# A change to a kernel

A Trainium2 kernel in raw Bass. Each change is traced through the code before it is run; then its result is given, and at the end why.

## The inputs

From the reference program:

~~~python
D_MODEL = 1024
BATCH = 1
SEQ = 512
DEPTH = 2
N_CONV_LAYERS = DEPTH // 2
N_ATTN_LAYERS = DEPTH - N_CONV_LAYERS
CONV_WIDTH = 31
HEAD_DIM = 64
N_Q_HEADS = D_MODEL // HEAD_DIM
N_KV_HEADS = 4
GQA_GROUP = N_Q_HEADS // N_KV_HEADS
WINDOW = 128
ROPE_THETA = 10000.0
N_EXPERTS = 16
N_GROUPS = 4
EXPERTS_PER_GROUP = N_EXPERTS // N_GROUPS
TOP_K = 2
D_EXPERT = D_MODEL // 2
EXPERT_BLOCK = 256
LN_EPS = 1e-5
NEG_INF = -1e30
DEEPNORM_ALPHA = (2.0 * DEPTH) ** 0.25
DEEPNORM_BETA = (8.0 * DEPTH) ** -0.25
kernel_name = "yoco_conformer_swa_sink_grouped_moe"
_drawn_inputs = setup_inputs
def setup_inputs(seed: int = 0) -> dict:
    key = jax.random.key(seed)
    ks = iter(jax.random.split(key, 32))
    f32 = jnp.float32
    def nrm(shape, scale):
        return jax.random.normal(next(ks), shape, f32) * scale
    D, E, F = D_MODEL, N_EXPERTS, D_EXPERT
    nA, nB = N_CONV_LAYERS, N_ATTN_LAYERS
    kvd = N_KV_HEADS * HEAD_DIM
    inp = {}
    inp['x'] = jax.random.normal(next(ks), (BATCH, SEQ, D), f32)
    inp['positions'] = jnp.broadcast_to(jnp.arange(SEQ, dtype=jnp.int32), (BATCH, SEQ))
    inp['conv_w1'] = nrm((nA, D, 2 * D), D ** -0.5)
    inp['conv_b1'] = nrm((nA, 2 * D), 0.02)
    inp['conv_dw'] = nrm((nA, CONV_WIDTH, D), CONV_WIDTH ** -0.5)
    inp['conv_dwb'] = nrm((nA, D), 0.02)
    inp['conv_ln_g'] = 1.0 + nrm((nA, D), 0.02)
    inp['conv_ln_b'] = nrm((nA, D), 0.02)
    inp['conv_w2'] = nrm((nA, D, D), D ** -0.5 * DEEPNORM_BETA)
    inp['conv_b2'] = nrm((nA, D), 0.02)
    inp['kv_w'] = jnp.concatenate([nrm((D, kvd), D ** -0.5),
                                   nrm((D, kvd), D ** -0.5 * DEEPNORM_BETA)], axis=1)
    inp['kv_b'] = nrm((2 * kvd,), 0.02)
    inp['attn_wq'] = nrm((nB, D, N_Q_HEADS * HEAD_DIM), D ** -0.5)
    inp['attn_bq'] = nrm((nB, N_Q_HEADS * HEAD_DIM), 0.02)
    inp['attn_sinks'] = nrm((nB, N_Q_HEADS), 1.0)
    inp['attn_wo'] = nrm((nB, N_Q_HEADS * HEAD_DIM, D), D ** -0.5 * DEEPNORM_BETA)
    inp['attn_bo'] = nrm((nB, D), 0.02)
    inp['router_w'] = nrm((D, E), D ** -0.5)
    inp['router_b'] = nrm((E,), 0.01)
    inp['moe_w_gate'] = nrm((DEPTH, E, D, F), D ** -0.5)
    inp['moe_w_up'] = nrm((DEPTH, E, D, F), D ** -0.5)
    inp['moe_w_down'] = nrm((DEPTH, E, F, D), F ** -0.5 * DEEPNORM_BETA)
    inp['ln_g'] = 1.0 + nrm((DEPTH, 2, D), 0.02)
    inp['ln_b'] = nrm((DEPTH, 2, D), 0.02)
    return inp
def setup_inputs(seed=0):
    import zlib
    import numpy as np
    out = dict(_drawn_inputs(seed))
    spreads = {}
    factors = {'conv_b1': 3.088,
     'conv_ln_g': 2.805,
     'conv_ln_b': 4.327,
     'kv_b': 3.937,
     'attn_bq': 44.364,
     'attn_sinks': 8.0}
    for name, (base, spread) in spreads.items():
        noise = np.random.default_rng([zlib.crc32(name.encode()), seed]).standard_normal(out[name].shape)
        drawn = base * np.exp(spread * noise) if base else spread * noise
        out[name] = __import__('jax').numpy.asarray(drawn.astype(out[name].dtype))
    for name, factor in factors.items():
        out[name] = (out[name] * factor).astype(out[name].dtype)
    return out
~~~

## The kernel

This version passes the check below. Parts that the changes do not touch are left out, as marked.

~~~python
import math
from contextlib import ExitStack
import concourse.bass as bass
from concourse import mybir
F32 = mybir.dt.float32
BF16 = mybir.dt.bfloat16
I32 = mybir.dt.int32
U32 = mybir.dt.uint32
ALU = mybir.AluOpType
ACT = mybir.ActivationFunctionType
AX = mybir.AxisListType
P = 128
D = 1024
S = 512
T = S // P
KD = D // P
CW = 31
HD = 64
HH = HD // 2
NQ = D // HD
NKV = 4
GQ = NQ // NKV
KVD = NKV * HD
E = 16
# ... lines 25 to 28 left out
CAP = 64
# ... lines 30 to 46 left out
def two_pi_parts():
    parts, rest = [], TWO_PI
    for bits in (6, 15, 24):
        part = math.floor(rest * 2.0 ** bits) / 2.0 ** bits
        parts.append(part)
        rest -= part
    return parts + [rest]
MAGIC = 1.5 * 2 ** 23
def trunk(nc, x_in, positions, conv_w1, conv_b1, conv_dw, conv_dwb, conv_ln_g, conv_ln_b,
# ... lines 56 to 63 left out
    with ExitStack() as ctx:
# ... lines 65 to 155 left out
        kr = view(2048, NKV, 2, HD)
        tq = [view(2560 + i * 256, 256) for i in range(2)]
        kT = view(3072, NKV, S)
# ... lines 159 to 162 left out
        oT = [view(11264 + i * D, KD, P) for i in range(2)]
# ... lines 164 to 174 left out
        yg = [[[slots[pair[t // 2]][:, (2 * (t % 2) + j) * D:(2 * (t % 2) + j + 1) * D] for j in range(2)]
               for t in range(T)] for pair in yg_slots]
# ... lines 177 to 193 left out
        ps = ctx.enter_context(nc.psum_tensor("ps", [P, 8, 512], F32))
# ... lines 195 to 277 left out
        s_firstx = sem("s_firstx")
        s_xp = sem("s_xp")
        s_diag = sem("s_diag")
        s_sum = sem("s_sum")
        s_rope = sem("s_rope")
        s_sin = sem("s_sin")
        s_ropeT = sem("s_ropeT")
        s_wkv = sem("s_wkv")
        s_wq = [sem(f"s_wq{i}") for i in range(2)]
        s_wo = [sem(f"s_wo{i}") for i in range(2)]
        bank_full = [sem(f"bank_full{i}") for i in range(3)]
        bank_read = [sem(f"bank_read{i}") for i in range(3)]
        s_kr = sem("s_kr")
        s_qr = sem("s_qr")
        s_S = sem("s_S")
        s_ss = sem("s_ss")
        s_negm = sem("s_negm")
        s_ex = sem("s_ex")
        s_pn = sem("s_pn")
        s_PTt = sem("s_PTt")
        s_PT = sem("s_PT")
        s_O = sem("s_O")
        s_oT = sem("s_oT")
        s_xb = sem("s_xb")
        s_out = sem("s_out")
        block = ctx.enter_context(nc.Block())
        w1_src = conv_w1[0].rearrange("(p k) (h n) -> p k h n", k=KD, h=2)
        w2_src = conv_w2[0].rearrange("(j p) n -> p j n", p=P)
        kv_src = kv_w.rearrange("(p k) n -> p k n", k=KD)
        wq_src = attn_wq[0].rearrange("(p k) n -> p k n", k=KD)
        wo_src = attn_wo[0].rearrange("(k p) n -> p k n", p=P)
        gate_src = moe_w_gate.rearrange("l e (p k) f -> p (l e) (k f)", k=KD)
        up_src = moe_w_up.rearrange("l e (p k) f -> p (l e) (k f)", k=KD)
# ... lines 311 to 325 stand in the diff
                pe.wait_ge(bank_read[bank - 5], n - 1)
        def full(eng, u):
            bank, n = place[u]
            eng.wait_ge(bank_full[bank - 5], n)
            return bank
        def taken(eng, u):
            bank, n = place[u]
            eng.wait_ge(bank_read[bank - 5], n)
        DWG = SHIFTS * (KD - DVE_TILES)
        wdw = wring[:, 0, 0:ROUNDS * DWG * GRP].rearrange("p (r g n) -> p r g n", r=ROUNDS, g=DWG)
        FIT = KD * F // REPW
        def shifted(c, q):
            slot_of, at = divmod(SHIFTS * (c - DVE_TILES) + q, FIT)
            return wring[:, 1 + slot_of, at * REPW:(at + 1) * REPW]
        def replicate(eng, c, shifts):
            eng.wait_ge(s_glu, c + 1)
            for s in shifts:
                for q in range(SHIFTS):
                    eng.dma_start(shifted(c, q)[s * GRP:(s + 1) * GRP, :],
                                  hpad[q * GRP:(q + 1) * GRP, c, s:s + REPW]).then_inc(s_rep[c - DVE_TILES], 16)
        def slot(i, *dims):
            v = wring[:, i, :]
            if len(dims) == 1:
                return v.rearrange("p (k n) -> p k n", k=dims[0])
            return v.rearrange("p (k h n) -> p k h n", k=dims[0], h=dims[1])
        def in_register(eng, reg, value):
            if isinstance(value, int):
                return value
            eng.reg_mov(reg, value)
            return eng.snap(reg, min_val=0, max_val=1 << 16)
        @block.sync
        def _(sp):
            def conv_in(c, n):
                at = P * (c % 2)
                for h in range(2):
                    sp.dma_start(slot(c // 2, KD, 2)[:, :, h, at:at + P * n],
# ... lines 362 to 367 left out
            for i in range(2):
                sp.dma_start(slot(4 + i, 4), w2_src[:, 4 * i:4 * i + 4, :]).then_inc(s_w2[i], 16)
            def weights(l, m):
                e, kind = divmod(m, 3)
                r = ring_order[l][m % RING]
                if kind == 2:
                    sp.dma_start(slots[r].rearrange("p (h n) -> p h n", h=2), down_src[:, E * l + e, :, :]
                                 ).then_inc(s_ring[r], 16)
                else:
                    sp.dma_start(slots[r], (gate_src, up_src)[kind][:, E * l + e, :]).then_inc(s_ring[r], 16)
            def consumed(l, m):
                e, kind = divmod(m, 3)
                sp.wait_ge(s_dn if kind == 2 else s_gud, E * l + e + 1)
# ... lines 381 to 398 left out
            sp.dma_start(slot(0, KD), kv_src).then_inc(s_wkv, 16)
            consumed(0, 3 * E - 7)
            sp.dma_start(slot(1, KD), wq_src[:, :, 0:512]).then_inc(s_wq[0], 16)
            consumed(0, 3 * E - 6)
            sp.dma_start(slot(2, KD), wq_src[:, :, 512:1024]).then_inc(s_wq[1], 16)
            sp.wait_ge(s_yg[T - 1], 32)
            consumed(0, 3 * E - 5)
            sp.dma_start(slot(3, KD), wo_src[:, :, 0:512]).then_inc(s_wo[0], 16)
            consumed(0, 3 * E - 2)
            sp.dma_start(slot(4, KD), wo_src[:, :, 512:1024]).then_inc(s_wo[1], 16)
            consumed(0, 3 * E - 1)
            weights(1, 0)
            full(sp, ("KV", T - 1))
            weights(1, 1)
            full(sp, ("Q0", T - 1))
            weights(1, 2)
            full(sp, ("Q1", T - 1))
            weights(1, 3)
            full(sp, ("W0", T - 1))
            weights(1, 4)
            full(sp, ("W1", T - 1))
# ... lines 420 to 429 left out
        def _(pe):
# ... lines 431 to 457 left out
            for c in range(KD):
# ... lines 459 to 463 left out
                w = slot(c // 2, KD, 2)
# ... lines 465 to 505 left out
            def stage_c(t):
# ... lines 507 to 512 left out
                for h in range(2):
                    for c in range(KD):
# ... lines 515 to 521 left out
                        last = pe.matmul(ps[:, 4 + h, :], hc[t % 2][:, c, :],
                                         slot(4 + c // 4, 4)[:, c % 4, h * 512:(h + 1) * 512],
# ... lines 524 to 647 left out
            def sums():
# ... lines 649 to 652 left out
                for t in range(T):
# ... lines 654 to 663 left out
                    def kept(first):
                        for i in range(2):
                            pe.wait_ge(s_yc, DEPTH * E - 1 + i)
                            for h in range(2):
                                part = slice(h * CAP, (h + 1) * CAP)
                                last = pe.matmul(halves[h], picksT[part, i, t * P:(t + 1) * P], ysb[i][part, :],
# ... lines 670 to 678 left out
            def experts(l):
                M0 = E * l
                def loaded(e, kind):
                    m = 3 * e + kind
                    r = ring_order[l][m % RING]
                    pe.wait_ge(s_ring[r], 16 * (3 * E // RING * l + m // RING + 1))
                    return slots[r].rearrange("p (k n) -> p k n", k=4 if kind == 2 else KD)
# ... lines 686 to 709 left out
                        pe.wait_ge(s_yc, e + M0)
                    down_products(4, hT[b], w, s_dn)
                def extras(e):
                    n = pe.value_load(extra[0:1, l, bass.ds(e, 1)], min_val=0, max_val=XBLK)
                    with pe.If(n > 0):
                        with pe.Fori(0, n):
                            now = pe.snap(g, min_val=1, max_val=4096)
                            pe.wait_ge(s_oxgT, now + 1)
                            quarter_products(5, (loaded(e, 0), loaded(e, 1)), s_ogate)
                            pe.wait_ge(s_oh, now)
                            pe.transpose(ps[:, 3, P:2 * P], ident[:, :], ident[:, :])
                            for c in range(2):
                                tr = pe.transpose(ps[:, 3, 2 * c * XROWS:2 * (c + 1) * XROWS], hhx[:, c::2],
                                                  ident[upper_half, upper_half])
                            tr.then_inc(s_oht, 1)
                            pe.wait_ge(s_ohTc, now)
                            w = loaded(e, 2)
                            pe.wait_ge(s_oyc, now)
                            quarter_down(7, w, s_od)
                            pe.reg_add(g, g, 1)
                for e in range(E):
                    if l == 1 and 8 <= e < 10:
                        turn_picks(e - 8)
                    stage_g(e, e % 2)
                    if e:
                        stage_h(e - 1, 1 - e % 2)
                    stage_u(e, e % 2)
                    if e:
                        stage_y(e - 1, 1 - e % 2)
                    else:
                        pe.wait_ge(s_xgT, M0 + 2)
                        pe.wait_ge(s_extra, l + 1)
                    extras(e)
# ... lines 743 to 750 stand in the diff
                    taken(pe, ("W0", t))
                    taken(pe, ("W1", t))
                elif kind in ("Xa", "Da"):
                    pe.wait_ge(s_ln, (T if kind == "Xa" else 2 * T) + t + 1)
                if kind in ("Xa", "Xb", "Da", "Db"):
                    j0 = 0 if kind[1] == "a" else 4
                    for j in range(4):
                        last = pe.transpose(ps[:, bank, j * P:(j + 1) * P], x_sb[:, t, j0 + j::KD], ident[:, :])
                elif kind in ("KV", "Q0", "Q1"):
                    taken(pe, ("Xa", t))
                    taken(pe, ("Xb", t))
                    w = {"KV": s_wkv, "Q0": s_wq[0], "Q1": s_wq[1]}[kind]
                    pe.wait_ge(w, 16)
                    at = {"KV": 0, "Q0": 1, "Q1": 2}[kind]
                    for k in range(KD):
                        last = pe.matmul(ps[:, bank, :], xTt[:, k, :], slot(at, KD)[:, k, :],
                                         start=(k == 0), stop=(k == KD - 1))
                elif kind == "KT":
                    pe.wait_ge(s_kr, t + 1)
                    for j in range(NKV):
                        last = pe.transpose(ps[:, bank, j * P:(j + 1) * P],
                                            kr[:, j, :, :].rearrange("p a b -> p (a b)"), ident[:, :])
                elif kind in ("QTa", "QTb"):
                    h = "ab".index(kind[2])
                    pe.wait_ge(s_qr, 2 * t + h + 1)
                    for j in range(4):
                        i = 8 * h + 2 * j
                        last = pe.transpose(ps[:, bank, j * P:(j + 1) * P],
                                            qr[:, i:i + 2, :].rearrange("p a b -> p (a b)"), ident[:, :])
                elif kind in ("W0", "W1"):
                    h = int(kind[1])
# ... lines 782 to 789 stand in the diff
                    last = rank_products(1, t, bank)
                else:
                    taken(pe, ("Da", t))
                    taken(pe, ("Db", t))
                    if t == T - 1:
                        pe.wait_ge(s_rwg, 2)
                    for k in range(KD):
                        last = pe.matmul(ps[:, bank, 0:E], xTt[:, k, :], (rwg if t == T - 1 else rw)[:, k, :],
                                         start=(k == 0), stop=(k == KD - 1))
                last.then_inc(bank_full[bank - 5], 1)
            def scores(t, kh):
                n = NKV * t + kh
                lo = 0 if t else P
                if kh == 0:
                    taken(pe, ("KT", t))
                    taken(pe, ("QTa", t))
                if kh == 2:
                    taken(pe, ("QTb", t))
                if n >= 1:
                    pe.wait_ge(s_ss, n)
                for j in range(2):
                    for r in range(2):
                        part = slice(r * HD, (r + 1) * HD)
                        last = pe.matmul(ps[:, r, j * 256 + lo:j * 256 + 256], qT[t % 2][part, 2 * kh + j, :],
                                         kT[part, kh, (t - 1) * P + lo:(t + 1) * P], start=True, stop=True)
                last.then_inc(s_S, 1)
            def turn(t, kh):
                n = NKV * t + kh
                pe.wait_ge(s_pn, n + 1)
                if n >= 1:
                    pe.wait_ge(s_PT, n)
                for i in range(GQ):
                    for s in range(0 if t else 1, 2):
                        last = pe.transpose(ps[:, 2 + i // 2, ((2 * i + s) % 4) * P:((2 * i + s) % 4 + 1) * P],
                                            pr[n % 2][:, i, s * P:(s + 1) * P], ident[:, :])
                last.then_inc(s_PTt, 1)
            def values(t, kh):
                n = NKV * t + kh
                pe.wait_ge(s_PT, n + 1)
                if n >= 1:
                    pe.wait_ge(s_oT, n)
                s0 = 0 if t else 1
                pt = PT.rearrange("p (r j s) n -> p r j s n", r=2, s=2)
                for s in range(s0, 2):
                    for r in range(2):
# ... lines 835 to 841 stand in the diff
                unit(u)
            for t in range(T):
                scores(t, 0)
                for kh, (early, late) in enumerate(fillers(t)):
                    for u in early:
                        unit(u)
                    if kh:
                        values(t, kh - 1)
                    for u in late:
                        unit(u)
# ... lines 852 to 860 stand in the diff
                if u[0] in "ER" and u[1] == T - 1:
                    idle(1, 8 if u[0] == "E" else 4)
            first_products(1, 24, T * KD)
            experts(1)
            sums()
        @block.vector
        def _(dve):
            done = [0]
            g = ctx.enter_context(dve.register("dve_extra"))
            r_dve = ctx.enter_context(dve.register("dve_r"))
            dve.reg_mov(g, 1)
            def own(ins):
                done[0] += 1
                ins.then_inc(s_dc, 1)
                dve.wait_ge(s_dc, done[0])
            dve.memset(dw_a.rearrange("p s c -> p (s c)"), 0.0).then_inc(s_dwzero, 1)
            for t in range(T):
                dve.wait_ge(s_x0T, t + 1)
                for h in range(2):
                    ins = dve.tensor_copy(xT[:, 4 * h:4 * h + 4, t * P:(t + 1) * P],
                                          ps[:, 2 * (t % 2) + h, :].rearrange("p (j n) -> p j n", j=4))
                ins.then_inc(s_xTd, 1)
            dve.wait_ge(s_b2, 16)
            own(dve.tensor_scalar(resrow, resrow, 1.0 / ALPHA, None, ALU.mult))
            for t in range(T):
                ins = dve.tensor_tensor(x_sb[:, t, :], x_sb[:, t, :], resrow, ALU.add)
            own(ins)
            dve.wait_ge(s_prT, 1)
            dve.tensor_copy(prmT[:, :], ps[:, 5, 0:NPRM])
            dve.tensor_copy(posT[:, :], ps[:, 5, 64:64 + T])
            dve.tensor_copy(wrep, ps[:, 5, P:P + ROUNDS * SHIFTS * (KD - DVE_TILES)])
            dve.wait_ge(s_pool0, 2)
            dve.tensor_reduce(fold, ident[:, :].rearrange("p (s j) -> p j s", s=SHIFTS), AX.X, ALU.add)
# ... lines 894 to 953 left out
            def norm_x(t, n, l, which, turned=None, pieces=1):
# ... lines 955 to 961 left out
                for i in range(pieces):
                    part = slice(i * D // pieces, (i + 1) * D // pieces)
                    dve.scalar_tensor_tensor(out=xt[:, part], in0=xt[:, part], scalar=rstd[:, n:n + 1],
                                             in1=lnrow[:, which, 1, part], op0=ALU.mult, op1=ALU.add).then_inc(s_ln, 1)
# ... lines 966 to 999 left out
            def places(l, t, bank):
                if l == 0:
                    dve.wait_ge(s_rank, t + 1)
                if t == T - 1:
                    dve.tensor_copy(cntf[:, 0, :], ps[:, bank, E:2 * E])
                taken_from = s_rankc if l == 0 else bank_read[bank - 5]
                dve.tensor_tensor(r2[:, :, :], onehot[:, :, t, :], ps[:, bank, 0:E].unsqueeze(1).to_broadcast([P, 2, E]),
                                  ALU.mult).then_inc(taken_from, 1)
                if l == 0:
                    dve.wait_ge(s_rankc, t + 1)
                else:
                    taken(dve, ("R", t))
                dve.tensor_reduce(place_f[:, :, t], r2[:, :, :], AX.X, ALU.add)
                with nc.allow_low_precision(reason="places are whole numbers below 2 ** 13"):
                    dve.tensor_reduce(place_i[:, :, t], r2[:, :, :], AX.X, ALU.add).then_inc(s_place, 1)
            def first_picks(l, t):
                if l == 0 and t == 0:
                    dve.wait_ge(s_xinit, 32)
                dve.wait_ge(s_place, T * l + t + 1)
                own(dve.tensor_scalar(firsts[:, t, :], first_rows[:, :], place_f[:, 0, t:t + 1], None, ALU.is_equal))
                dve.scalar_tensor_tensor(out=firsts[:, t, :], in0=first_rows[:, :], scalar=place_f[:, 1, t:t + 1],
                                         in1=firsts[:, t, :], op0=ALU.is_equal, op1=ALU.add).then_inc(s_first, 1)
# ... lines 1022 to 1040 left out
            for t in range(T):
                if t >= 2:
                    places(0, t - 2, 7)
                    first_picks(0, t - 2)
# ... lines 1045 to 1048 left out
                if t == T - 1:
                    def turned():
                        places(0, T - 2, 7)
# ... lines 1052 to 1055 left out
                    first_picks(0, T - 2)
# ... lines 1057 to 1065 left out
            places(0, T - 1, 7)
            first_picks(0, T - 1)
            table(0)
            def experts(l):
                M0 = E * l
                W0 = 7 * l
# ... lines 1072 to 1074 left out
                def copy_t(e, eh, b, later):
                    arrived = in_register(dve, r_dve, 16 * QUADS * (eh + W0))
# ... lines 1077 to 1123 left out
            def pick(part):
                if part == 0:
                    dve.wait_ge(s_kept, 1)
                elif part < 3:
                    for t in range(2 * part - 2, 2 * part):
# ... lines 1129 to 1132 left out
                elif part == 3:
                    own(dve.tensor_reduce(hit, hits, AX.X, ALU.add))
                    own(dve.tensor_tensor(gate_far, gate_w[:, :, :], hit, ALU.subtract))
                elif part == 4:
# ... lines 1137 to 1151 left out
                                                 op0=ALU.mult, op1=ALU.add))
                    norm_x(t, n + t, 1, 1, pieces=2 if t == T - 1 else 1)
            def combine(l, n):
                dve.wait_ge(s_xal, T * (l + 1))
                for t in range(T):
                    y0, y1 = yg[l][t]
                    dve.wait_ge(s_yg[t], 32 * (l + 1))
                    own(dve.scalar_tensor_tensor(out=x_sb[:, t, :], in0=y1, scalar=gate_w[:, 1, t:t + 1],
                                                 in1=x_sb[:, t, :], op0=ALU.mult, op1=ALU.add))
                    dve.wait_ge(s_y0g, T * l + t + 1)
                    dve.tensor_tensor(x_sb[:, t, :], x_sb[:, t, :], y0, ALU.add).then_inc(s_cmb, 1)
                    dve.wait_ge(s_cmb, T * l + t + 1)
                    norm_x(t, n + t, l, 1)
            experts(0)
            combine(0, n)
            n += T
            dve.wait_ge(s_ropeT, 1)
            dve.wait_ge(s_rows1, 16 * 2)
            def rotate(t, src, heads, dst, tmp):
                cs = cosb[:, t, :].unsqueeze(1).to_broadcast([P, heads, HH])
                sn = sinb[:, t, :].unsqueeze(1).to_broadcast([P, heads, HH])
                lo, hi = src[:, :, 0:HH], src[:, :, HH:HD]
                ta = tmp[0].rearrange("p (h d) -> p h d", h=heads)
                tb = tmp[1].rearrange("p (h d) -> p h d", h=heads)
                dve.tensor_tensor(ta, lo, cs, ALU.mult)
                own(dve.tensor_tensor(tb, hi, sn, ALU.mult))
                own(dve.tensor_tensor(dst[0], ta, tb, ALU.subtract))
                dve.tensor_tensor(ta, hi, cs, ALU.mult)
                own(dve.tensor_tensor(tb, lo, sn, ALU.mult))
                return dve.tensor_tensor(dst[1], ta, tb, ALU.add)
            def norm_tile(t, n):
                if t == 0:
                    dve.wait_ge(s_rows3, 16 * 3)
# ... lines 1185 to 1190 stand in the diff
            def take(u, n):
                kind, t = u
                if kind == "E":
# ... lines 1194 to 1202 stand in the diff
                    if t >= 1:
                        full(dve, ("KT", t - 1))
                    dve.tensor_tensor(v_sb[:, t, :], ps[:, bank, KVD:2 * KVD], kvrow[:, KVD:2 * KVD], ALU.add)
                    dve.tensor_tensor(k_sb, ps[:, bank, 0:KVD], kvrow[:, 0:KVD], ALU.add
                                      ).then_inc(bank_read[bank - 5], 1)
                    taken(dve, u)
                    own(rotate(t, k_sb.rearrange("p (h d) -> p h d", h=NKV), NKV,
                               (kr[:, :, 0, 0:HH], kr[:, :, 0, HH:HD]), tk))
                    dve.tensor_copy(kr[:, :, 1, :], kr[:, :, 0, :]).then_inc(s_kr, 1)
                elif kind in ("Q0", "Q1"):
                    h = int(kind[1])
                    if t >= 1:
                        full(dve, ("QT" + "ab"[h], t - 1))
                    dve.tensor_tensor(q_sb, ps[:, bank, :], bqrow[:, h * 512:(h + 1) * 512], ALU.add
                                      ).then_inc(bank_read[bank - 5], 1)
                    taken(dve, u)
                    part = qr[:, 8 * h:8 * h + 8, :]
                    rotate(t, q_sb.rearrange("p (h d) -> p h d", h=8), 8,
                           (part[:, :, 0:HH], part[:, :, HH:HD]), tq).then_inc(s_qr, 1)
                elif kind in ("W0", "W1"):
                    h = int(kind[1])
                    dve.wait_ge(s_xb, t + 1)
# ... lines 1225 to 1232 stand in the diff
            def soft(t, kh):
                m = NKV * t + kh
                lo = 0 if t else P
                dve.wait_ge(s_S, m + 1)
                if m >= 2:
                    dve.wait_ge(s_PTt, m - 1)
                sc = ps[:, 0:2, :].rearrange("p a (j s) -> p (a j) s", j=2)[:, :, lo:256]
                sv = pr[m % 2][:, :, lo:256]
                dve.scalar_tensor_tensor(out=sv, in0=sc, scalar=1.0 / math.sqrt(HD),
                                         in1=mask[:, lo:256].unsqueeze(1).to_broadcast([P, GQ, 256 - lo]),
                                         op0=ALU.mult, op1=ALU.add).then_inc(s_ss, 1)
                dve.wait_ge(s_ss, m + 1)
                gq = slice(kh * GQ, (kh + 1) * GQ)
                own(dve.tensor_reduce(mxs[:, gq], sv, AX.X, ALU.max))
                sk = sinkb[:, gq].rearrange("p (j r) -> p r j", r=2)
                mx = mxs[:, gq].rearrange("p (r j) -> p r j", r=2)
                own(dve.tensor_tensor(mx, mx, sk, ALU.max))
                dve.tensor_tensor(exs[:, 0, gq].rearrange("p (r j) -> p r j", r=2), sk, mx, ALU.subtract)
                dve.tensor_scalar(negm[:, gq], mxs[:, gq], -1.0, None, ALU.mult).then_inc(s_negm, 1)
            def normed_probs(t, kh):
                m = NKV * t + kh
                lo = 0 if t else P
                gq = slice(kh * GQ, (kh + 1) * GQ)
                dve.wait_ge(s_ex, m + 1)
                own(dve.tensor_tensor(den[:, gq], den[:, gq], exs[:, 1, gq], ALU.add))
                own(dve.reciprocal(rden[:, gq], den[:, gq]))
                sv = pr[m % 2][:, :, lo:256]
                dve.tensor_tensor(sv, sv, rden[:, gq].unsqueeze(2).to_broadcast([P, GQ, 256 - lo]), ALU.mult
                                  ).then_inc(s_pn, 1)
            for u in first_units:
                take(u, n)
# ... lines 1264 to 1269 stand in the diff
                    for u in early + late:
# ... lines 1271 to 1277 stand in the diff
            table(1)
            experts(1)
            dve.wait_ge(s_rows2, 16 * 2)
            combine_last(n)
        @block.scalar
        def _(act):
            g = ctx.enter_context(act.register("act_extra"))
            act.reg_mov(g, 1)
            nth = ctx.enter_context(act.register("act_nth"))
            act.sem_inc(s_oyc, 1)
            act.sem_inc(s_oy, 16 * QUADS)
            for t in range(T):
                act.dma_start(x_sb[:, t, :], x_rows[:, t, :]).then_inc(s_x[t], 16)
            act.dma_start(prm[PB1:PB1 + 16, :], conv_b1.rearrange("a (j p) -> (a j) p", p=P)).then_inc(s_small, 16)
            act.dma_start(prm[PDWB:PDWB + KD, :], conv_dwb.rearrange("a (j p) -> (a j) p", p=P)).then_inc(s_small, 16)
            act.dma_start(prm[PGAM:PGAM + KD, :], conv_ln_g.rearrange("a (j p) -> (a j) p", p=P)).then_inc(s_small, 16)
            act.dma_start(prm[PBET:PBET + KD, :], conv_ln_b.rearrange("a (j p) -> (a j) p", p=P)).then_inc(s_small, 16)
            taken_cols = slice(0, P * DVE_TILES)
            act.dma_start(dw_r[0:16, taken_cols], conv_dw[0, 0:16, taken_cols]).then_inc(s_small, 16)
            act.dma_start(dw_r[16:CW, taken_cols], conv_dw[0, 16:CW, taken_cols]).then_inc(s_small, 16)
            act.dma_start(pos_i[:, :], positions.rearrange("a (t p) -> (a t) p", p=P)).then_inc(s_small, 16)
            act.wait_ge(s_dwzero, 1)
            groups = SHIFTS * (KD - DVE_TILES)
            for r in range(ROUNDS):
                n = min(SHIFTS, CW - SHIFTS * r)
                act.dma_start(dw_a[groups * r:groups * (r + 1), 0:n, :],
                              conv_dw[0, SHIFTS * r:SHIFTS * r + n, P * DVE_TILES:].rearrange("s (g c) -> g s c", c=GRP)
                              ).then_inc(s_dwload, 16)
            act.dma_start(resrow, conv_b2[0].partition_broadcast(P)).then_inc(s_b2, 16)
            def norm_rows(l, w, signal):
                act.dma_start(lnrow[:, w, 0, :], ln_g[l, w].partition_broadcast(P)).then_inc(signal, 16)
                act.dma_start(lnrow[:, w, 1, :], ln_b[l, w].partition_broadcast(P)).then_inc(signal, 16)
            def later_loads():
# ... lines 1311 to 1315 left out
                for l in range(DEPTH):
                    for w, src in enumerate((ln_g, ln_b)):
# ... lines 1318 to 1365 left out
            def permuted(l, t):
                act.wait_ge(s_ln, 2 * T * l + t + 1)
                act.activation(x_perm[l][t], x_sb[:, t, :].rearrange("p (j k) -> p k j", k=KD), ACT.Copy).then_inc(s_xp, 1)
            silu_conv(0)
            for t in range(T):
# ... lines 1371 to 1374 left out
                if t == T - 2:
                    permuted(0, 0)
                    permuted(0, 1)
            permuted(0, T - 2)
            normed(T - 1)
            permuted(0, T - 1)
# ... lines 1381 to 1386 left out
            def experts(l):
# ... lines 1388 to 1425 left out
                for i in range(2):
                    for a, bank in enumerate(FIRST_BANKS[l]):
# ... lines 1428 to 1455 left out
            def take(u):
                kind, t = u
                into = {"Xa": xTt[:, 0:4, :], "Xb": xTt[:, 4:8, :], "Da": xTt[:, 0:4, :], "Db": xTt[:, 4:8, :],
                        "KT": kT[:, :, t * P:(t + 1) * P], "QTa": qT[t % 2][:, 0:4, :],
                        "QTb": qT[t % 2][:, 4:8, :]}.get(kind)
                if kind == "E" and t == T - 1:
                    act.wait_ge(s_zl, 2)
                    act.activation(aff[:, t, :], zlog[:, :], ACT.Sigmoid, scale=-1.0).then_inc(s_aff, 1)
                elif kind == "E":
                    bank = full(act, u)
                    act.activation(aff[:, t, :], ps[:, bank, 0:E], ACT.Sigmoid).then_inc(bank_read[bank - 5], 1)
                if into is not None:
                    bank = full(act, u)
                    act.activation(into, ps[:, bank, :].rearrange("p (j n) -> p j n", j=4), ACT.Copy
                                   ).then_inc(bank_read[bank - 5], 1)
            def exps(t, kh):
                m = NKV * t + kh
# ... lines 1473 to 1479 left out
                act.activation(exs[:, 1, gq], exs[:, 0, gq], ACT.Exp).then_inc(s_ex, 1)
            def keep_pt(t, kh):
                m = NKV * t + kh
                act.wait_ge(s_PTt, m + 1)
                if m >= 1:
                    act.wait_ge(s_O, m)
                s0 = 0 if t else 1
                pt = PT.rearrange("p (i s) n -> p i s n", s=2)[:, :, s0:2, :]
                src = ps[:, 2:4, :].rearrange("p a (i s n) -> p (a i) s n", i=2, s=2)[:, :, s0:2, :]
                act.activation(pt, src, ACT.Copy).then_inc(s_PT, 1)
            def keep_o(t, kh):
                m = NKV * t + kh
                act.wait_ge(s_O, m + 1)
                if t >= 2 and kh == 0:
                    full(act, ("W1", t - 2))
                act.activation(oT[t % 2][:, 2 * kh:2 * kh + 2, :], ps[:, 4, 0:256].rearrange("p (j n) -> p j n", j=2),
                               ACT.Copy).then_inc(s_oT, 1)
            for i, u in enumerate(first_units):
                take(u)
                if i == 1:
                    gated_y(0, T - 1)
            act.dma_start(resrow, attn_bo[0].partition_broadcast(P)).then_inc(s_rows3, 16)
            norm_rows(1, 0, s_rows3)
            for t in range(T):
                for kh, (early, late) in enumerate(fillers(t)):
                    if kh:
                        exps(t, kh)
                    for u in early:
                        take(u)
                    if kh == 0:
                        exps(t, 0)
                    if kh:
                        keep_o(t, kh - 1)
# ... lines 1513 to 1527 stand in the diff
            for t in range(T - 1):
                act.wait_ge(s_ln, 3 * T + t + 1)
                act.dma_start(out_rows[:, t, :], x_sb[:, t, :]).then_inc(s_out, 16)
            act.wait_ge(s_ln, 4 * T + 1)
            act.dma_start(out_rows[:, T - 1, D // 2:], x_sb[:, T - 1, D // 2:]).then_inc(s_out, 16)
            act.wait_ge(s_out, 16 * (T + 1))
        @block.gpsimd
        def _(pool):
            done = [0]
            g = ctx.enter_context(pool.register("pool_extra"))
            r_pool = ctx.enter_context(pool.register("pool_r"))
            pool.reg_mov(g, 1)
            nth = ctx.enter_context(pool.register("pool_nth"))
            pool.sem_inc(s_oxgT, 1)
            def own(ins):
                done[0] += 1
                ins.then_inc(s_pc, 1)
                pool.wait_ge(s_pc, done[0])
            own(pool.memset(ident[:, :], 0.0))
            pool.affine_select(out=ident[:, :], in_=ident[:, :], compare_op=ALU.not_equal, fill=1.0, base=0,
                               pattern=[[-1, P]], channel_multiplier=1).then_inc(s_pool0, 1)
            pool.memset(half[:, :], -0.5)
            pool.memset(zero[:, :], 0.0)
            pool.memset(hpad[:, :, CW - 1 + S:PADW], 0.0)
            pool.memset(hpad[:, :, 0:CW - 1], 0.0).then_inc(s_pool0, 1)
            pool.wait_ge(s_small, 16 * 7)
            pool.tensor_copy(pos_f[:, :], pos_i[:, :]).then_inc(s_rope, 1)
            own(pool.memset(ones[:, :], 1.0))
            pool.affine_select(out=upper[:, :], in_=ones[:, :], compare_op=ALU.is_gt, fill=0.0, base=0,
                               pattern=[[1, P]], channel_multiplier=-1)
            own(pool.memset(mask[:, :], 0.0))
            pool.affine_select(out=mask[:, 0:P], in_=mask[:, 0:P], compare_op=ALU.is_gt, fill=NEG, base=0,
# ... lines 1560 to 1584 left out
            for part in two_pi_parts():
                own(pool.tensor_scalar(tmp, turns, part, None, ALU.mult))
# ... lines 1587 to 1669 left out
            def residual(t):
                full(pool, ("Xa", t))
                full(pool, ("Xb", t))
# ... lines 1673 to 1692 left out
def kernel(**inputs):
# ... lines 1694 to 1699 left out
    for name in _INS:
        a = _np.ascontiguousarray(inputs[name])
        arrays[f"in_{name}_dram"] = a
        args.append(nc.dram_tensor(f"in_{name}_dram", a.shape, _mybir.dt.from_np(a.dtype), kind="ExternalInput").ap())
    for i, (shape, dtype) in enumerate(_OUTS):
        dt = _mybir.dt.from_np(_np.dtype(dtype))
        args.append(nc.dram_tensor(f"out_{i}_dram", shape, dt, kind="ExternalOutput").ap())
# ... lines 1707 to 1710 left out
~~~

## The check

Each version is built for the chip and then run in the instruction-level simulator with its race detector on. The run must end, and the outputs must be finite and agree with the reference within bounds. A version can fail by a data race, a semaphore race, a deadlock, NaN or inf, wrong values, a read of memory that it has not written, or a refusal by the build. The simulator fills memory that was never written with NaN and refuses most reads of bytes that still belong to an earlier tile.

## Change 1, to the kernel above

~~~diff
--- before.py
+++ after.py
@@ -311,15 +311,34 @@
         down_src = moe_w_down.rearrange("l e (h p j) n -> p (l e) h (j n)", h=2, p=P)
         D_BANK = (6, 6, 0, 2)
         def fillers(t):
+            if t == T - 1:
+                return [((("W0", t - 1),), (("R", t - 3),)), ((("W1", t - 1),), ()),
+                        ((("P0", t),), (("Da", t - 2), ("Db", t - 2))), ((("P1", t),), (("E", t - 2),))]
             plan = [("Xa Xb", "KV R"), ("Q0", "W0"), ("Q1", "KT"), ("QTa W1", "QTb Da Db E")]
             lag = {"X": 1, "K": 1, "Q": 1, "W": -1, "D": -2, "E": -2, "R": -3}
             units = [[[(u, t + lag[u[0]]) for u in part.split()] for part in pair] for pair in plan]
             return [tuple([(u, n) for u, n in part if 0 <= n < T] for part in pair) for pair in units]
         first_units = [(u, 0) for u in "Xa Xb KV Q0 Q1 KT QTa QTb".split()]
-        last_units = [("R", T - 3), ("W0", T - 1), ("Da", T - 2), ("Db", T - 2), ("E", T - 2), ("R", T - 2),
-                      ("W1", T - 1), ("Da", T - 1), ("Db", T - 1), ("E", T - 1), ("R", T - 1)]
-        order = first_units + [u for t in range(T) for pair in fillers(t) for part in pair for u in part] + last_units
-        place = {u: (5 + i % 3, i // 3 + 1) for i, u in enumerate(order)}
+        last_units = [("P2", T - 1), ("Da", T - 2), ("Db", T - 2), ("P3", T - 1), ("W0", T - 1), ("W1", T - 1), ("R", T - 3),
+                      ("E", T - 2), ("Da", T - 1), ("Db", T - 1), ("R", T - 2), ("E", T - 1), ("R", T - 1)]
+        def placed():
+            wanted = first_units + [u for t in range(T) for pair in fillers(t) for part in pair for u in part] + last_units
+            found, uses, held, bank = {}, {5: 0, 6: 0, 7: 0}, [], 7
+            for u in wanted:
+                if u == ("R", T - 3):
+                    held = []
+                if u in found or u[0] in ("P1", "P2", "P3"):
+                    continue
+                for v in ((("W0", T - 1), ("W1", T - 1)) if u[0] == "P0" else (u,)):
+                    bank = 5 + (bank - 4) % 3
+                    while bank in held:
+                        bank = 5 + (bank - 4) % 3
+                    uses[bank] += 1
+                    found[v] = (bank, uses[bank])
+                if u[0] == "P0":
+                    held = [found["W0", T - 1][0], found["W1", T - 1][0]]
+            return found
+        place = placed()
         def free(pe, u):
             bank, n = place[u]
             if n > 1:
@@ -743,8 +762,24 @@
                 stage_h(E - 1, 1)
                 stage_y(E - 1, 1)
             experts(0)
+            def part(i):
+                t = T - 1
+                pe.wait_ge(s_oT, NKV * t + i + 1)
+                for h in range(2):
+                    u = (f"W{h}", t)
+                    if i == 0:
+                        free(pe, u)
+                        pe.wait_ge(s_wo[h], 16)
+                    for k in (2 * i, 2 * i + 1):
+                        last = pe.matmul(ps[:, place[u][0], :], oT[t % 2][:, k, :], slot(3 + h, KD)[:, k, :],
+                                         start=(k == 0), stop=(k == KD - 1))
+                    if i == NKV - 1:
+                        last.then_inc(bank_full[place[u][0] - 5], 1)
             def unit(u):
                 kind, t = u
+                if kind[0] == "P":
+                    part(int(kind[1]))
+                    return
                 free(pe, u)
                 bank = place[u][0]
                 if kind == "Da" and t == T - 1:
@@ -782,8 +817,6 @@
                     pe.wait_ge(s_oT, NKV * (t + 1))
                     pe.wait_ge(s_wo[h], 16)
                     for k in range(KD):
-                        if u == ("W1", T - 1) and k == KD - 2:
-                            unit(("R", T - 2))
                         last = pe.matmul(ps[:, bank, :], oT[t % 2][:, k, :], slot(3 + h, KD)[:, k, :],
                                          start=(k == 0), stop=(k == KD - 1))
                 elif kind == "R":
@@ -835,7 +868,7 @@
                         last = pe.matmul(ps[r * HD:(r + 1) * HD, 4, 0:256], v_sb[:, t - 1 + s, kh * HD:(kh + 1) * HD],
                                          pt[:, r, :, s, :], start=(s == s0), stop=(s == 1))
                 last.then_inc(s_O, 1)
-            first_after = {("W1", T - 1): (0, 3), ("Db", T - 1): (3, 7), ("E", T - 1): (7, 20), ("R", T - 1): (20, 24)}
+            first_after = {("R", T - 3): (0, 3), ("Db", T - 1): (3, 7), ("E", T - 1): (7, 20), ("R", T - 1): (20, 24)}
             pe.wait_ge(s_yg[0], 32)
             idle(0, 32)
             for u in first_units:
@@ -852,9 +885,12 @@
                     if kh + 1 < NKV:
                         scores(t, kh + 1)
                     turn(t, kh)
+                if t == T - 1:
+                    for u in last_units[0:2]:
+                        unit(u)
                 values(t, NKV - 1)
-            for u in last_units:
-                if u != ("R", T - 2):
+            for u in last_units[2:]:
+                if u[0] not in ("W0", "W1"):
                     unit(u)
                 if u in first_after:
                     first_products(1, *first_after[u])
@@ -1185,6 +1221,7 @@
                 taken(dve, ("W0", t))
                 taken(dve, ("W1", t))
                 def turned():
+                    places(1, T - 2, full(dve, ("R", T - 2)))
                     full(dve, ("Da", t))
                     full(dve, ("Db", t))
                 norm_x(t, n + t, 1, 0, turned if t == T - 1 else None)
@@ -1194,9 +1231,12 @@
                     if t == T - 1:
                         bank = full(dve, u)
                         unscaled_logits(1, n + t, ps[:, bank, 0:E], bank_read[bank - 5])
+                        first_picks(1, T - 2)
                     route(1, t)
+                    if t == T - 2:
+                        norm_tile(T - 1, n)
                     return
-                if kind[0] in "XD" or kind in ("KT", "QTa", "QTb"):
+                if kind[0] in "XDP" or kind in ("KT", "QTa", "QTb") or u == ("R", T - 2):
                     return
                 bank = full(dve, u)
                 if kind == "KV":
@@ -1225,8 +1265,6 @@
                     half_x = x_sb[:, t, h * 512:(h + 1) * 512]
                     dve.scalar_tensor_tensor(out=half_x, in0=half_x, scalar=ALPHA, in1=ps[:, bank, :],
                                              op0=ALU.mult, op1=ALU.add).then_inc(bank_read[bank - 5], 1)
-                    if h == 1 and t == T - 1:
-                        norm_tile(t, n)
                 else:
                     places(1, t, bank)
                     first_picks(1, t)
@@ -1264,6 +1302,8 @@
             for t in range(T):
                 soft(t, 0)
                 for kh, (early, late) in enumerate(fillers(t)):
+                    if kh == NKV - 1 and t == T - 1:
+                        norm_tile(t - 1, n)
                     normed_probs(t, kh)
                     if kh == 0 and t >= 2:
                         norm_tile(t - 2, n)
@@ -1271,7 +1311,6 @@
                         take(u, n)
                     if kh + 1 < NKV:
                         soft(t, kh + 1)
-            norm_tile(T - 2, n)
             for u in last_units:
                 take(u, n)
             n += T
@@ -1513,15 +1552,17 @@
                     for u in late:
                         take(u)
                     keep_pt(t, kh)
+                    if t == T - 1 and kh < 2:
+                        permuted(1, kh)
+                if t == T - 1:
+                    take(last_units[1])
                 keep_o(t, NKV - 1)
                 if t == 0:
                     act.wait_ge(s_ln, 2 * T)
                     norm_rows(1, 1, s_rows2)
-            permuted(1, 0)
-            permuted(1, 1)
-            for u in last_units:
+            for u in last_units[2:]:
                 take(u)
-                if u == ("E", T - 2):
+                if u == ("Db", T - 2):
                     permuted(1, T - 2)
             permuted(1, T - 1)
             experts(1)
~~~

### Trace

1. Hunks in order, T=4.
- `fillers(3)` is rewritten around `P0`, `P1`. `last_units` is reordered, and `placed()` replaces the round robin over banks 5–7.
- PE gains `part(i)`, which splits `W0(3)`/`W1(3)` into four parts. `unit` dispatches `P*`. The nested `R(2)` inside `W1(3)` goes.
- `first_after` is keyed on `R(1)`. `P2` and `Da(2)` run before `values(3,3)`, and the rest skips W.
- DVE: `turned` takes `R(2)`; `E(3)` calls `first_picks(1,2)`; `E(2)` calls `norm_tile(3)`; `norm_tile(2)` moves to kh=3.
- ACT: `permuted(1,0..1)` move into t=3, `Da(2)` is taken before `keep_o(3,3)`, and `permuted(1,2)` follows `Db(2)`.

2. Placement by hand. `bank` starts at 7, so the first unit gets 5. Each bank has 13 uses after t=2 (last `Da0`, `Db0`, `E0`). At t=3: W0(2)=(5,14), R0=(6,14), W1(2)=(7,14). `P0` gives W0(3)=(5,15), W1(3)=(6,15), and `held=[5,6]`. Then Da1=(7,15), Db1=(7,16), E1=(7,17), Da2=(7,18), Db2=(7,19). R1 clears `held`: R1=(5,16), E2=(6,16), Da3=(7,20), Db3=(5,17), R2=(6,17), E3=(7,21), R3=(5,18). The `while` always ends, since 7 is never held.

3. Does the PE issue order match these counts? PE runs W0(2), R0, W1(2), P0, Da1, Db1, P1, E1, P2, Da2, Db2, P3, R1, E2, Da3, Db3, R2, E3, R3. Within each bank that order is increasing. Every placed unit has `free` before its first write, which needs the preceding reader (n−1), so DVE and ACT increments of one `bank_read` cannot swap. Bank 6 goes W1(3) by DVE, then E2 by ACT, then R2 by DVE, each gated by the previous one. The semaphore-race question closes there.

4. The split accumulation. P0 multiplies k=0,1 with `start=(k == 0)`; P1 k=2,3; P2 k=4,5; P3 k=6,7 with stop and `bank_full`. `keep_o(3,kh)` writes `oT[1][:, 2*kh:2*kh + 2, :]`, and `s_oT >= 12+i+1` matches it. Could another start clear the partial sum? The Trainium skill's PSUM page states that a first matmul clears written bits over its whole bank and quadrants. Between P0 and P3 the visible PE writes are scores in 0–1, turns in 2–3, values in 4 and units in 7. Banks 5 and 6 stay untouched, so both sums survive.

5. Can P0–P3 hang? P0 needs `s_oT` 13: ACT `keep_o(3,0)` at kh=1, fed by `values(3,0)`, issued before P0. P1 needs 14: `values(3,1)` precedes it at kh=2, and ACT reaches `keep_o(3,1)` without waiting on P1. P2 needs 15: `values(3,2)` at kh=3. ACT takes `P*` as no-ops. P3 needs 16: `values(3,3)` was issued; ACT first takes Da2, which PE issued before those values, then runs `keep_o(3,3)`. Db2's `free` needs count 18, which is that take. No cycle.

6. Da1 waits for `s_ln` 10 (`norm_tile(1)`, DVE kh=0). Da2 waits for 11: `norm_tile(2)` precedes `normed_probs(3,3)`, which `turn(3,3)` already required. `norm_tile(2)` itself needs W0(2), W1(2), read at kh=0 and kh=1.

7. Is `xTt` overwritten under a matmul? ACT writes Da2 after bank 7 reached 17, the read of E1's finished logits. Da3 is copied after ACT itself waited for E2's `bank_full`. Both reuses close. Db2 into columns 4–7 lies behind the same E1 read.

8. The end on DVE: W0(3), W1(3), R1, E2 with `route(1,2)`, then `norm_tile(3)`. Its `turned` waits for R2, Da3, Db3. PE reaches R2 after R1 (needs W0(3) read), E2 (W1(3) read), Da3 (W0/W1 taken, Db2 read) and Db3 (R1 read). None needs `norm_tile(3)`. Routing of tile 2 is already done when R2 needs it. `full` returns the bank, so `places(1, 2, ...)` gets 6, and its increment is count 17.

9. `first_products`: with 8 pieces a tile, (0,3) and (3,7) use tile 0, and (7,20) reaches tile 2. `first_picks(1,2)` now runs in DVE's E3 step after `unscaled_logits`. PE issues E3 before (7,20), so the wait can be met. `s_place` 7 was given inside `turned`. `s_first` still rises in tile order. P3's wait on `s_oT` 16 precedes (0,3), so attention banks 0–4 have been read.

10. The wo halves: sync refills after `full` of W0(3) and W1(3), now (5,15) and (6,15), incremented only by the last matmul of P3. No early overwrite of slots 3 or 4.

11. Earlier permutes: `permuted(1,0)` waits for `s_ln` 9 and `permuted(1,1)` for 10; both tiles are normalised by then, at t=2 and t=3 kh=0. Does the destination overlap live attention data? `x_perm`'s view is left out. Does a Pool step that scales `x_sb` follow `s_xp` alone? `permuted(1,1)` now precedes transposes Da1/Db1; the Pool lines are left out. No printed line shows either conflict. `permuted(1,2)` still follows ACT's take of Db2.

12. Operands: the new matmuls have the old W shapes cut in k, with 512 fp32 columns, one bank. The name `part` inside other PE functions is a local slice, so it does not disturb the new function. Tuples concatenate in `early + late`.

13. Every printed wait is satisfiable and ordered. The riskiest new access is the accumulation left open in banks 5 and 6, closed by `while bank in held` and by `free` at i=0. The residual risk is the early permute against unseen views and Pool waits. The forecast is a pass.

Verdict before the run: it passes the check (chance of passing: 76 in 100).

### Result

The version passed the check.

## Why change 1 passed

A near version deadlocked:

~~~text
DeadlockException: Deadlock detected!
simulate(): machine quiescent with 38 timeline(s) still parked — deadlock:
  core 0 I-10567: parked on SemWait { wait: SyncWait { sync_type: semaphore, id: 235, ant_name: Some("s_O"), wait_mode: sem_ge_imm, wait_value: Some(16), wait_reg: None }, receive_overhead_ns: 8 }
  core 0 I-12817: parked on SemWait { wait: SyncWait { sync_type: semaphore, id: 141, ant_name: Some("s_mv"), wait_mode: sem_ge_imm, wait_value: Some(16), wait_reg: None }, receive_overhead_ns: 35 }
[cut]
~~~

From that version to this one (the hunks that bear on the fault; 4 others are left out):

~~~diff
--- before.py
+++ after.py
@@ -887,8 +887,8 @@
                     turn(t, kh)
                 if t == T - 1:
-                    for u in last_units[0:3]:
+                    for u in last_units[0:2]:
                         unit(u)
                 values(t, NKV - 1)
-            for u in last_units[3:]:
+            for u in last_units[2:]:
                 if u[0] not in ("W0", "W1"):
                     unit(u)
@@ -1555,11 +1555,13 @@
                     if t == T - 1 and kh < 2:
                         permuted(1, kh)
+                if t == T - 1:
+                    take(last_units[1])
                 keep_o(t, NKV - 1)
                 if t == 0:
                     act.wait_ge(s_ln, 2 * T)
                     norm_rows(1, 1, s_rows2)
-            for u in last_units:
+            for u in last_units[2:]:
                 take(u)
-                if u == ("E", T - 2):
+                if u == ("Db", T - 2):
                     permuted(1, T - 2)
             permuted(1, T - 1)
~~~

Rule, from the code: PE issues in order, so nothing queued ahead of `values(3,3)` may need an ACT step that ACT reaches only after waiting for those values.

The riskiest place is the tail of t=3, where `Da(2)`=(7,18) and `Db(2)`=(7,19) share bank 7 because banks 5 and 6 are held. `free` for `Db(2)` therefore waits for `bank_read` 18, which ACT gives when it takes `Da(2)`.

The near version issued `last_units[0:3]`, so `Db(2)` stood before `values(t, NKV - 1)`. ACT reached `keep_o(t, NKV - 1)` first and took `Da(2)` only in the later loop. `keep_o(3,3)` waits `act.wait_ge(s_O, m + 1)` with m=15, the printed wait of I-10567 for `s_O` 16. PE waits for ACT's read, and ACT waits for the values behind it. The message prints no PE wait, so that half is inferred from the code. The wait for `s_mv` 16 is likely downstream.

This version cuts the cycle twice: `for u in last_units[0:2]:` puts `Db(2)` after the values, and `take(last_units[1])` copies `Da(2)` before `keep_o`. By the code either alone would cut it (not run).

The open sums survive because `while bank in held` keeps other units out of banks 5 and 6.

On a chip. No chip run of this version is shown, and a pass in the simulator leaves that open.

The trace in hindsight. The forecast was right. Step 5 decided it: it names `keep_o(3,3)`, `values(3,3)`, and `Db(2)` needing count 18 from the take of `Da(2)`. The bank counts of step 2 recount correctly.

Step 11 is false in "`permuted(1,1)` now precedes transposes Da1/Db1" as to Da1: ACT releases PE with `keep_pt(3,1)`, issued just before `permuted(1,1)`, so no printed line orders `permuted(1,1)` and the transposes of Da1; those of Db1 do follow it, since their `free` needs ACT's take of Da1. By the printed lines both only read the tile.

Steps 8, 9 and 11 lean on left-out lines: `rank_products` and `route`, `first_products`, and the `x_perm` view with the Pool waits. The pass settles for the simulator the doubt about the early permutes.

To carry over. When transposes move ahead of a product on PE's in-order queue and share one PSUM bank, check that the engine which frees the bank does so before its own wait for that product.
